# A change to a kernel

A Trainium2 kernel in raw Bass. Each change is traced through the code before it is run; then its result is given, and at the end why.

## The inputs

From the reference program:

~~~python
D_MODEL = 1024
BATCH = 1
SEQ = 128
DEPTH = 1
DEC_BATCH = 1
DEC_SEQ = 2048
PAST_LEN = 128
GRID_W = 64
D_HYENA = 512
D_RET = 512
N_RET_HEADS = 4
RET_HEAD_DIM = D_RET // N_RET_HEADS
RET_CHUNK = 128
SHORT_CONV = 3
FILTER_EMB = 33
FILTER_HIDDEN = 64
N_EXPERTS = 16
EC_CAPACITY_FACTOR = 2
D_EXPERT = 1024
ROPE_BASE = 10000.0
EPS = 1e-6
IN_COLS = 3 * D_HYENA + 4 * D_RET + 2 * D_MODEL
kernel_name = "hybrid_hyena_retention_ec_dit_step"
F32 = jnp.float32
~~~

The reference program's inputs, by name, type and shape:

~~~text
x_prompt: float32 [1, 128, 1024]
x_sample: float32 [1, 2048, 1024]
state_ret_fwd: float32 [1, 1, 4, 128, 128]
state_ret_bwd: float32 [1, 1, 4, 128, 128]
c: float32 [1, 1024]
c_ctx: float32 [1024]
w_mod: float32 [1, 1024, 6144]
b_mod: float32 [1, 6144]
norm1_g: float32 [1, 1024]
w_in: float32 [1, 1024, 5632]
hy_conv_w: float32 [1, 3, 1536]
hy_conv_b: float32 [1, 1536]
hy_f_w1: float32 [1, 33, 64]
hy_f_b1: float32 [1, 64]
hy_f_freq: float32 [1, 64]
hy_f_w2: float32 [1, 64, 64]
hy_f_b2: float32 [1, 64]
hy_f_w3: float32 [1, 64, 1024]
hy_decay: float32 [1, 1024]
hy_bias: float32 [1, 512]
ret_decay_fwd: float32 [1, 4]
ret_decay_bwd: float32 [1, 4]
ret_gn_g: float32 [1, 512]
w_hy_o: float32 [1, 512, 1024]
w_ret_o: float32 [1, 512, 1024]
w_out: float32 [1, 1024, 1024]
norm2_g: float32 [1, 1024]
w_router: float32 [1, 1024, 16]
w_e_gate: float32 [1, 16, 1024, 1024]
w_e_up: float32 [1, 16, 1024, 1024]
w_e_down: float32 [1, 16, 1024, 1024]
norm_f_g: float32 [1024]
~~~

## The kernel

This version passes the check below. Parts that the changes do not touch are left out, as marked.

~~~python
import numpy as np
import concourse.bass as bass
from concourse import mybir
from contextlib import ExitStack
F32 = mybir.dt.float32
I32 = mybir.dt.int32
BF16 = mybir.dt.bfloat16
F32R = mybir.dt.float32r
ALU = mybir.AluOpType
ACT = mybir.ActivationFunctionType
AX = mybir.AxisListType
P = 128
DM = 1024
KT = DM // P
LAT, CTX = 2048, 128
NLAT = LAT // P
NT = NLAT + 1
TOK = LAT + CTX
DH = 512
CB = DH // P
# ... lines 21 to 23 left out
N2, K1 = 32, 64
# ... lines 25 to 27 left out
class Steps:
    def __init__(self, sem, steps):
        self.sem = sem
        self.steps, self.k, self.next = list(steps), len(steps), 0
        assert len(set(self.steps)) == self.k
    def give(self, eng):
        eng.sem_inc(self.sem, 2 * self.k)
# ... lines 35 to 55 left out
    sb = lambda n, sh, dt=F32: ctx.enter_context(nc.sbuf_tensor(f"{phase}_{n}", sh, dt))
    pb = lambda n, sh: ctx.enter_context(nc.psum_tensor(f"{phase}_{n}", sh, F32))
    def sem(n):
        s["own"].append(s["stack"].enter_context(nc.semaphore(f"{phase}_{n}")))
        return s["own"][-1]
    return sb, pb, sem, lambda n, steps: Steps(sem(n), steps)
HAD = 16
def had(sp, *sems):
    for each in sems:
        for sem in each if isinstance(each, list) else [each]:
            sp.sem_inc(sem, HAD)
def retire(sp, s):
    for sem in s["last"]:
# ... lines 69 to 71 left out
def constants():
# ... lines 73 to 83 left out
    cf, ctf = position_features(np.arange(CTX, dtype=f8), CTX)
    cb, ctb = position_features(CTX - np.arange(CTX, dtype=f8), CTX)
    c["z"] = np.concatenate([np.concatenate([zf, cf], 1), np.concatenate([zb, cb], 1)], 0)
    negt = np.zeros((P, N2 + 2))
# ... lines 88 to 94 left out
    f1 = np.stack([np.cos(ph), np.sin(ph)], axis=2).reshape(P, P)
# ... lines 96 to 142 left out
    c["sel"] = (q[:, None] % 32 == np.arange(2)[None, :])
# ... lines 144 to 150 left out
def phase_filters(nc, d, s):
    CH, WB = 12, 3
    CHUNKS = [(512 * b, min(512, TOK - 512 * b)) for b in range(5)]
    NP = N2 // 2
    PARTS = {0: 5, 2: 6, 3: 7, 5: 8, 6: 9, 8: 10, 9: 11}
    ROWS = {0: 4, 2: 5, 3: 6, 4: 7, 6: 8, 7: 9, 9: 10, 10: 11}
    COLUMNS_AT = 1
# ... lines 158 to 189 stand in the diff
        ls, lc, lz, ld = sem("ld_cond"), sem("ld_mod"), sem("ld_layer1"), sem("ld_filter")
        wld = [sem(f"wmod{j}") for j in range(WB)]
# ... lines 192 to 197 left out
        PM, AM = counted("pe_mod", ["parts"]), counted("act_mod", ["parts"])
        PR, AR, GR = counted("pe_mod_row", ["row"]), counted("act_mod_row", ["row"]), counted("pool_mod_row", ["row"])
        PT, PS = counted("pe_taps", ["taps"]), counted("pe_spec", ["spec"])
# ... lines 201 to 207 stand in the diff
            def _(sp):
                had(sp, kst)
                sp.dma_start(zt[:], d["z"]).then_inc(lz, 16)
                sp.dma_start(fcol[:], d["f_col"]).then_inc(lz, 16)
                sp.wait_ge(bar, 2)
                for h, (r1, r2) in enumerate(((0, 0), (33, 64))):
                    sp.dma_start(w1[r1:r1 + 33, 64 * h:64 * h + 64], d["f_w1"]).then_inc(lz, 16)
                    sp.dma_start(w2[r2:r2 + 64, 64 * h:64 * h + 64], d["f_w2"]).then_inc(lz, 16)
                sp.dma_start(cond[:], d["cond"]).then_inc(ls, 16)
                sp.dma_start(sel[:], d["sel"]).then_inc(lc, 16)
                def chunk(t):
                    if t >= WB:
                        sp.wait_ge(PM.sem, PM.at(t - WB, "parts"))
# ... lines 221 to 223 left out
                for dst, src in ((w3, "f_w3"), (negt, "negt"), (cf, "cf"), (bias0, "hy_bias")):
                    sp.dma_start(dst[:], d[src]).then_inc(ld, 16)
                sp.dma_start(f1[:].rearrange("p a b -> p (a b)"), d["f1"]).then_inc(ld, 16)
                for n in range(2):
                    for h in range(2):
                        sp.dma_start(dec[64 * h:64 * h + 64, 3 * n, :], d["decay"][h ^ n:(h ^ n) + 1, :].partition_broadcast(64))\
                          .then_inc(ld, 16)
                    sp.dma_start(dec[:, n + 1, :], d["decay"][n:n + 1, :].partition_broadcast(P)).then_inc(ld, 16)
                sp.dma_start(bmod[:], d["b_mod"].partition_broadcast(2)).then_inc(lc, 16)
                sp.dma_start(g1n[:], d["norm1_g"]).then_inc(lc, 16)
# ... lines 234 to 236 left out
                for p in range(NP):
                    if p in PARTS and PARTS[p] + WB < CH:
                        chunk(PARTS[p] + WB)
                    if p % 2 == 1:
                        t = 2 * p + 1
                        sp.wait_ge(AS.sem, AS.at(t, "spec"))
                        sp.dma_start(d["kspec"][:, t - 3:t + 1, :], spec[:, t // 4 % 2]).then_inc(kst[t // 4 % 2], 16)
                    if p in (7, 9):
                        sp.wait_ge(PM.sem, PM.at(9 if p == 7 else 10, "parts"))
# ... lines 246 to 249 left out
                    if p == 11:
                        sp.wait_ge(PM.sem, PM.at(11, "parts"))
                        for h in range(2):
# ... lines 253 to 265 stand in the diff
                    steps.give(pe)
                def layer(n):
# ... lines 268 to 271 left out
                    w, src = (w1, zt) if n < 5 else (w2, hid1)
                    pe.matmul(pa[:, b, 0:m], w[:], src[:, at:at + m], start=True, stop=True).then_inc(*PL.inc(f"z{n}"))
                def mod_parts(t):
                    pe.wait_ge(wld[t % WB], 16 * (t // WB + 1))
                    pe.wait_ge(AM.sem, AM.at(t - 1, "parts"))
                    for k in range(KT):
                        g = 32 * (k % 4)
                        mm = pe.matmul(pm[g:g + 32, :], scond[:, k, :], wm[:, t % WB, k, :], start=(k < 4), stop=(k >= 4))
                    mm.then_inc(*PM.inc("parts"))
                def mod_row(t):
                    pe.wait_ge(AM.sem, AM.at(t, "parts"))
                    pe.wait_ge(AR.sem, AR.at(t - 1, "row"))
                    pe.matmul(pmt[0:2, :], sel[:], parts[:, t % 2, :], start=True, stop=True).then_inc(*PR.inc("row"))
                def taps_mm(p):
# ... lines 286 to 295 left out
                    else:
                        for n in range(2):
                            rows = slice(64 * n, 64 * n + 64)
                            pe.matmul(to[n], hid2[rows, LAT:TOK], w3[rows, :], start=True, stop=True).then_inc(*PT.inc("taps"))
# ... lines 300 to 325 left out
                for p in range(NP):
# ... lines 327 to 333 left out
                    if p == COLUMNS_AT:
                        pe.wait_ge(GR.sem, GR.at(3, "row"))
# ... lines 336 to 340 left out
                for r in range(2):
                    pe.wait_ge(AS.sem, AS.at(N2 - 2 + r, "spec"))
                    pe.wait_ge(VT.sem, VT.at(N2 + 1, "taps"))
# ... lines 344 to 348 left out
            def _(act):
# ... lines 350 to 353 left out
                act.activation(scond[:, :, 0:2], cond[:], ACT.Silu).then_inc(silu, 1)
                act.wait_ge(bar, 4)
                def argument(n):
# ... lines 357 to 359 left out
                    act.activation(arg[:, at:at + m], pa[:, b, 0:m], ACT.Identity,
                                   bias=fb[:, n // 5:n // 5 + 1], scale=fcol[:, 1:2]).then_inc(*AL.inc(f"a{n}"))
# ... lines 362 to 366 left out
                def envelope(t):
# ... lines 368 to 370 left out
                    act.activation(env[:, t % 4, :], dec[:, which, :], ACT.Exp, scale=negt[:, t:t + 1]).then_inc(*AE.inc("env"))
                def spectrum(t):
                    act.wait_ge(PS.sem, PS.at(t, "spec"))
                    if t < N2:
                        act.wait_ge(kst[t // 4 % 2], 16 * (t // 8) + HAD)
                        act.activation(spec[:, t // 4 % 2, t % 4, :], ps[:, t % 2, :], ACT.Copy).then_inc(*AS.inc("spec"))
                    else:
                        act.activation(cspec[:, t - N2, :], ps[:, t % 2, :], ACT.Copy).then_inc(*AS.inc("spec"))
                def mod_parts(t):
                    act.wait_ge(PM.sem, PM.at(t, "parts"))
                    act.wait_ge(PR.sem, PR.at(t - 2, "row"))
                    act.activation(parts[:, t % 2, :], pm, ACT.Copy).then_inc(*AM.inc("parts"))
                def mod_row(t):
                    act.wait_ge(PR.sem, PR.at(t, "row"))
                    act.activation(mrow[:, 512 * t:512 * t + 512], pmt[0:2, :], ACT.Copy).then_inc(*AR.inc("row"))
# ... lines 386 to 424 left out
            def _(v):
                for steps in (VL, VT):
                    steps.give(v)
                v.memset(w1[:], 0.0).then_inc(bar, 1)
                v.memset(w2[:], 0.0).then_inc(bar, 1)
                v.memset(scond[:], 0.0).then_inc(bar, 1)
                v.wait_ge(lz, 16 * 6)
                v.tensor_tensor(fb[:], fcol[:, 0:3:2], fcol[:, 1:2].broadcast_to([P, 2]), ALU.mult).then_inc(bar, 1)
# ... lines 433 to 447 left out
                def taps_of(t):
# ... lines 449 to 458 left out
                    v.tensor_tensor(taps[0:1, t % 4, :], taps[0:1, t % 4, :], bias0[:], ALU.add).then_inc(*VT.inc("taps"))
# ... lines 460 to 462 left out
                v.scalar_tensor_tensor(dec[:], dec[:], -1.0, dec[:], ALU.mult, ALU.max).then_inc(bar, 1)
# ... lines 464 to 481 left out
            def _(g):
                GR.give(g)
                g.wait_ge(lc, 16 * 4)
                for t in range(CH):
                    cut = slice(512 * t, 512 * t + 512)
                    g.wait_ge(AR.sem, AR.at(t, "row"))
                    g.tensor_tensor(mrow[:, cut], mrow[:, cut], bmod[:, cut], ALU.add).then_inc(*GR.inc("row"))
# ... lines 489 to 526 left out
    sb = lambda n, sh, dt=F32: ctx.enter_context(nc.sbuf_tensor(n, sh, dt))
    sem = lambda n: ctx.enter_context(nc.semaphore(n))
# ... lines 529 to 548 left out
def log_decays_vector(v, lg, raw, tmp, done_a, done_v):
    a, y, w, r, e = (tmp[:, n, :] for n in range(5))
    v.scalar_tensor_tensor(a, raw[:], -1.0, raw[:], ALU.mult, ALU.max).then_inc(done_v, 1)
# ... lines 552 to 565 left out
    v.scalar_tensor_tensor(lg[:], raw[:], 0.0, e, ALU.min, ALU.subtract).then_inc(done_v, 1)
# ... lines 567 to 572 left out
def phase_tokens(nc, d, s):
    with ExitStack() as ctx:
        sb, pb, sem, counted = makers(nc, ctx, s, "tokens")
# ... lines 576 to 598 left out
        raw = sb("raw", [P, 8])
        lg = s["lg"]
        tmp = sb("tmp", [P, 5, 8])
        expo = sb("expo", [P, 2])
        zeta = sb("zeta", [P, 8])
        dec = sb("dec", [P, 8])
# ... lines 605 to 611 stand in the diff
        hst = sem("st_h")
        qst = [sem(f"st_qk{h}") for h in range(2)]
        vst = [sem(f"st_v{h}") for h in range(2)]
        sst = [sem(f"st_state{h}") for h in range(2)]
        kst = [sem(f"st_kvb{h}") for h in range(2)]
        fin = sem("st_final")
# ... lines 618 to 626 left out
        LOOP = NLAT - 2
        with nc.Block() as block:
            @block.sync
            def _(sp):
                had(sp, hst, qst, vst, kst, sst)
# ... lines 632 to 637 stand in the diff
                def load_rope(t, h):
                    sp.wait_ge(VB.sem, VB.at(t - 2, "k"))
                    sp.dma_start(rope[:, h].rearrange("p a b -> p (a b)"), d["rope"][take(t, 1)])\
                      .then_inc(rld[h], 16)
                def stores(t, h, more):
                    context = isinstance(t, int) and t == NLAT
                    sp.wait_ge(AF.sem, AF.at(t, "h3"))
                    sp.wait_ge(VF.sem, VF.at(t, "h7"))
                    sp.dma_start(d["hT"][:, :, take(t * P, P)], hT[:]).then_inc(hst, 16)
                    if more:
                        load_x(t + 2, h)
                    if not context:
                        sp.wait_ge(VB.sem, VB.at(t - 1, "s3"))
                        sp.dma_start(d["state"][take(t, 1)], state[:, h, :]).then_inc(sst[h], 16)
# ... lines 652 to 654 left out
                    sp.dma_start(d["v"][take(t, 1)], vs[:, h, :]).then_inc(vst[h], 16)
                    sp.wait_ge(GB.sem, GB.at(t, "gs"))
                    sp.dma_start(d["gs"][take(t, 1)], gs[:, h, :]).then_inc(vst[h], 16)
                    sp.wait_ge(AB.sem, AB.at(t, "kT"))
                    sp.dma_start(d["qkT"][take(t, 1)], qkT[:, h].rearrange("p a b -> p (a b)")).then_inc(qst[h], 16)
                    sp.wait_ge(AB.sem, AB.at(t, "kvb"))
                    if context:
                        sp.dma_start(d["new_b"].rearrange("e p c -> p e c"),
                                     kvb[:, h, :].rearrange("p (e c) -> p e c", e=HEADS)).then_inc(kst[h], 16)
                        sp.wait_ge(VB.sem, VB.at(t, "s3"))
                        sp.dma_start(d["new_f"].rearrange("e p c -> p e c"),
                                     kvf[:].rearrange("p (e c) -> p e c", e=HEADS)).then_inc(fin, 16)
                    else:
                        sp.dma_start(d["kvb"][take(t, 1)], kvb[:, h, :]).then_inc(kst[h], 16)
# ... lines 669 to 674 left out
                sp.dma_start(state[:, 0, :], d["state_f"]).then_inc(lds, 16)
                sp.wait_ge(ldc, 48)
                sp.wait_ge(lds, 16)
                with sp.Fori(0, LOOP // 2, 1) as i:
                    for h in range(2):
                        stores(i * 2 + h, h, True)
# ... lines 681 to 694 stand in the diff
                PB.give(pe)
                def front(t, h):
# ... lines 697 to 745 left out
            def _(act):
# ... lines 747 to 749 left out
                def decays():
# ... lines 751 to 755 left out
                    act.activation(dec[:], lg[:], ACT.Exp, scale=float(P)).then_inc(cs, 1)
# ... lines 757 to 772 left out
                def turned(t, h, cond):
                    act.wait_ge(PF.sem, PF.at(t, "xT"))
                    act.wait_ge(hst, 16 * t + HAD)
# ... lines 776 to 789 left out
                def back_1(t, h, k):
                    act.wait_ge(PB.sem, PB.at(t, "v"))
                    act.wait_ge(vst[h], 32 * k + HAD)
# ... lines 793 to 797 left out
                    act.wait_ge(qst[h], 16 * k + HAD)
# ... lines 799 to 801 left out
                    act.wait_ge(kst[h], 16 * k + HAD)
# ... lines 803 to 831 left out
            def _(v):
                VF.give(v)
                VB.give(v)
                v.memset(eps[:], EPS).then_inc(cs, 1)
                def split(m):
                    n, k = PIECES[m]
                    v.wait_ge(w_act, m + 1)
                    flat = lambda a: a[:, n, k:k + 2].rearrange("p a b -> p (a b)")
                    v.tensor_tensor(flat(wl), early[:, m % EARLY], flat(wh).bitcast(F32), ALU.subtract).then_inc(w_dve, 1)
                def turned(t, h, cond):
                    v.wait_ge(PF.sem, PF.at(t, "xT"))
                    v.wait_ge(hst, 16 * t + HAD)
                    v.wait_ge(AF.sem, AF.at(t - 1, "high"))
                    for m in range(KT // 2, KT):
                        v.tensor_scalar(hT[:, m, :], tp[:, P * m:P * m + P], s["scale1"][:, m, cond:cond + 1],
                                        s["shift1"][:, m, cond:cond + 1], ALU.mult, ALU.add).then_inc(*VF.inc(f"h{m}"))
# ... lines 848 to 854 left out
                def front(t, h, cond):
                    turned(t, h, cond)
# ... lines 857 to 881 left out
                def back_2(t, h, k):
                    v.wait_ge(PB.sem, PB.at(t, "kvf"))
                    context = isinstance(t, int) and t == NLAT
                    if isinstance(t, int) and t == 0:
                        v.wait_ge(lds, 16)
                    if not context:
                        v.wait_ge(sst[1 - h], 16 * (k + h) + HAD)
# ... lines 889 to 907 left out
                v.wait_ge(ldc, 48)
# ... lines 909 to 931 left out
            def _(g):
                GB.give(g)
                g.wait_ge(cs, 4)
                g.wait_ge(ldc, 48)
# ... lines 936 to 945 left out
                with g.Fori(0, NLAT // 2, 1) as i:
                    for h in range(2):
                        back(i * 2 + h, h, i)
                back(NLAT, 0, NLAT // 2)
ZW = TOK + 4
SPANS = [(512 * b, min(512, TOK - 512 * b)) for b in range(5)]
COLUMNS = [(436 * b, min(436, TOK - 436 * b)) for b in range(5)]
def place_of(token):
    return token + 1 if token < LAT else token + 3
def phase_hyena_in(nc, d, s):
    GR = N2 // 4
    NB = len(COLUMNS)
# ... lines 958 to 972 stand in the diff
        HALF = KT // 2
        staged = [c[:, 0, :], c[:, 1, :], z[:], u[:]]
        PIECES = [(b, HALF * g) for b in range(NB) for g in range(2)]
# ... lines 976 to 987 left out
        ldc = sem("ld_hyc")
        xst = sem("st_x2")
# ... lines 990 to 995 stand in the diff
        PT, PS = counted("pe_turn", turns), counted("pe_stage", stages)
        AZ = counted("act_z", sum([zs[m] + [f"c{m}"] for m in range(3)], []))
# ... lines 998 to 1001 left out
        def bank(i, m, b):
            return ((3 * i + m) * NB + b) % 4
        def before(i, m, b):
            n = (3 * i + m) * NB + b - 4
            return n // (3 * NB), zs[n // NB % 3][n % NB]
        with nc.Block() as block:
# ... lines 1008 to 1013 stand in the diff
                    sp.wait_ge(VW.sem, VW.at(i, f"w{m - 1}") if m else VW.at(i - 1, "w2"))
                    sp.dma_start(raw[:], d["w_hy"][i, :, m]).then_inc(wld, 16)
                def store_stage(i, g):
                    sp.wait_ge(AS.sem, AS.at(i, f"S{g}"))
# ... lines 1018 to 1023 stand in the diff
                    sp.dma_start(piece(m)[0], d["hT"][:, k:k + HALF, at:at + n]).then_inc(hld[m % 4], 16)
                weights(0, 1)
                for i in range(CB):
                    weights(i, 2)
                    if i + 1 < CB:
# ... lines 1029 to 1031 left out
                    if i + 1 < CB:
                        weights(i + 1, 1)
                        sp.wait_ge(VC.sem, VC.at(i, "b2"))
                        sp.dma_start(d["x2"][i], c[:, 0, 1:ZW - 1]).then_inc(xst, 16)
                    for g in range(4, GR):
                        store_stage(i, g)
                    sp.wait_ge(VT.sem, VT.at(i, "TC"))
                    sp.dma_start(d["uctx"][:, P * i:P * i + P], uc[:]).then_inc(cst, 16)
# ... lines 1040 to 1049 stand in the diff
                    steps.give(pe)
                pe.wait_ge(ldc, 32)
                def turn(i, g):
                    if g < 2:
                        pe.wait_ge(VT.sem, VT.at(i - 1, f"T{GR - 1}" if g else "TC"))
# ... lines 1055 to 1058 left out
                    if g == GR:
                        pe.transpose(pt[:, 0, 0:P], u[:, LAT:TOK], s["ident"][:]).then_inc(*PT.inc("TC"))
# ... lines 1061 to 1065 left out
                def stage(i, g):
                    pe.wait_ge(VT.sem, VT.at(i, f"T{g}"))
                    pe.wait_ge(AS.sem, AS.at(i, f"S{g - 1}") if g else AS.at(i - 1, f"S{GR - 1}"))
                    for r in range(2):
                        rows = slice(K1 * r, K1 * r + K1)
                        mm = pe.matmul(ps[:, r, 0:256], f1[rows, P * r:P * r + P], ut[rows, g % 2, :], start=True, stop=True)
# ... lines 1072 to 1076 left out
                for i in range(CB):
                    for m in range(3):
                        slot = (3 * i + m) % 2
                        pe.wait_ge(VW.sem, VW.at(i, f"w{m}"))
                        for b, (at, n) in enumerate(COLUMNS):
                            if (3 * i + m) * NB + b >= 4:
# ... lines 1083 to 1096 left out
                for k in range(5, GR + 1):
                    transform(CB - 1, k)
            @block.scalar
            def _(act):
# ... lines 1101 to 1106 stand in the diff
                    act.wait_ge(PZ.sem, PZ.at(i, "z04") if m == 2 else PZ.at(i - 1, zs[m + 1][4]))
                    act.activation(wh[:, slot].rearrange("p a b -> p (a b)"), raw[:].rearrange("p a b -> p (a b)"),
                                   ACT.Copy).then_inc(*AW.inc(f"w{m}"))
                def spectrum(i, g):
                    act.wait_ge(PS.sem, PS.at(i, f"S{g}"))
                    act.wait_ge(ust[g % 2], 16 * (i * (GR // 2) + g // 2) + HAD)
# ... lines 1113 to 1130 left out
                for i in range(CB):
                    for m in range(3):
# ... lines 1133 to 1136 left out
                        for b in range(NB):
                            for half in range(2):
# ... lines 1139 to 1141 left out
                                if k and (m == 2 or i) and (m, b, half) != (2, NB - 1, 1):
                                    spectrum(i if m == 2 else i - 1, k - 1)
                        act.wait_ge(AZ.sem, AZ.at(i, zs[m][NB - 1]))
                        if m == 0:
                            act.wait_ge(xst, i * 16 + HAD)
# ... lines 1147 to 1149 left out
                        act.activation(c[:, m % 2, 1:ZW - 1], z[:, 1:ZW - 1], ACT.Identity,
                                       bias=conv[:, i:i + 1, m, 3], scale=conv[:, i:i + 1, m, 1]).then_inc(*AZ.inc(f"c{m}"))
                    spectrum(i, 3)
                for g in range(4, GR):
                    spectrum(CB - 1, g)
            @block.vector
            def _(v):
# ... lines 1157 to 1162 stand in the diff
                    flat = lambda a: a.rearrange("p a b -> p (a b)")
                    v.tensor_tensor(flat(wl[:, slot]), flat(raw[:]), flat(wh[:, slot]).bitcast(F32), ALU.subtract)\
                     .then_inc(*VW.inc(f"w{m}"))
                def turned(i, g):
                    if g == GR:
                        v.wait_ge(PT.sem, PT.at(i, "TC"))
                        v.wait_ge(cst, 16 * i + HAD)
# ... lines 1170 to 1172 left out
                    v.wait_ge(PS.sem, PS.at(i, f"S{g - 2}") if g >= 2 else PS.at(i - 1, f"S{g + GR - 2}"))
                    v.tensor_copy(ut[:, g % 2, :], pt[:, g % 2, 0:256]).then_inc(*VT.inc(f"T{g}"))
                def convolve(i, m):
                    v.wait_ge(AZ.sem, AZ.at(i, f"c{m}"))
                    for step, (tap, off) in (("a", (0, 0)), ("b", (2, 2))):
                        if step == "b":
                            v.wait_ge(VC.sem, VC.at(i, f"a{m}"))
                        v.scalar_tensor_tensor(c[:, m % 2, 1:ZW - 1], z[:, off:off + ZW - 2],
                                               conv[:, i:i + 1, m, tap], c[:, m % 2, 1:ZW - 1],
# ... lines 1182 to 1216 left out
def phase_middle(nc, d, s):
    SL = 4
    ROUNDS = NLAT + 1
# ... lines 1220 to 1223 left out
    with ExitStack() as ctx:
        sb, pb, sem, counted = makers(nc, ctx, s, "middle")
# ... lines 1226 to 1234 left out
        x2 = sb("x2", [P, 2, LAT])
# ... lines 1236 to 1238 left out
        cf = sb("cfx", [P, 512])
# ... lines 1240 to 1254 left out
        dec = sb("dec5", [P, 8])
# ... lines 1256 to 1260 left out
        on = sb("on", [P, 2, 512])
# ... lines 1262 to 1267 left out
        py, pcr, pcy = bank[:, 0:4, :], bank[:, 0:2, :], bank[:, 4, :]
# ... lines 1269 to 1275 left out
        ldx, stx = sem("ld_context"), sem("st_context")
        ldq = [sem(f"ld_q{h}") for h in range(2)]
        sty = [sem(f"st_y{h}") for h in range(2)]
# ... lines 1279 to 1281 left out
        ldc = sem("ld_c5")
        ld = [sem(f"ld_chunk{m}") for m in range(SL)]
        st = [sem(f"st_yret{h}") for h in range(2)]
# ... lines 1285 to 1295 left out
        with nc.Block() as block:
            @block.sync
            def _(sp):
# ... lines 1299 to 1309 left out
                def load(r):
# ... lines 1311 to 1318 left out
                    if r != NLAT:
                        sp.dma_start(sf[:, m], d["state"][take(t, 1)]).then_inc(ld[m], 16)
                        sp.dma_start(kvb[:, m], d["kvb"][take(t, 1)]).then_inc(ld[m], 16)
                def load_x2(i):
                    if i >= 2:
                        sp.wait_ge(VH.sem, VH.at(i - 2, "y3"))
                    sp.dma_start(x2[:, i % 2, :], d["x2"][take(i, 1), :, 0:LAT]).then_inc(ldq[i % 2], 16)
                def load_q(i):
                    if i >= 2:
                        sp.wait_ge(PH.sem, PH.at(i - 2, "y3"))
                    sp.dma_start(qall[:, i % 2], d["qspec"][:, :, take(i * P, P)]).then_inc(ldq[i % 2], 16)
# ... lines 1330 to 1335 stand in the diff
                sp.dma_start(back_state[:, 0, :], d["state_b"]).then_inc(ldc, 16)
                load(0)
                load_pair(2)
# ... lines 1339 to 1344 stand in the diff
                    sp.dma_start(dst, src).then_inc(ldx, 16)
                for r in range(ROUNDS):
# ... lines 1347 to 1350 left out
                    if r + 3 < ROUNDS:
                        load(r + 3)
                    if r == DONE:
                        load_x2(0)
                        load_x2(1)
                        for h in range(2):
                            sp.wait_ge(stp[h], 16 * PAIRS // 2 + HAD)
                        load_q(0)
                        load_q(1)
                    if r == DONE + 2:
                        sp.wait_ge(cdv, 7)
                        sp.dma_start(d["yhy"][:, :, LAT:TOK], yc[:]).then_inc(stx, 16)
                    if r in TURNS:
                        i = TURNS[r]
                        if i + 2 < CB:
                            load_q(i + 2)
# ... lines 1367 to 1376 stand in the diff
                    steps.give(pe)
                def front(t):
# ... lines 1379 to 1403 left out
                def scores(r):
                    m = r % SL
                    pe.wait_ge(ld[m], 80 * (r // SL) + (48 if r == NLAT else 80))
# ... lines 1407 to 1443 left out
                pe.wait_ge(ldc, 32)
# ... lines 1445 to 1479 left out
            def _(act):
# ... lines 1481 to 1487 left out
                def back(t):
                    act.wait_ge(stp[t % 2], 16 * (t // 2) + HAD)
# ... lines 1490 to 1498 left out
                def copy(r):
                    h = r % 2
                    act.wait_ge(PY.sem, PY.at(r, "yT"))
                    act.wait_ge(st[h], 16 * (r // 2) + HAD)
                    act.activation(yT[:, h].rearrange("p a b -> p (a b)"), pY[:], ACT.Copy).then_inc(*AY.inc("yT"))
                    act.wait_ge(AY.sem, AY.at(r, "yT"))
                    act.dma_start(d["yret"][:, :, take(chunk(r) * P, P)], yT[:, h]).then_inc(st[h], 16)
                front(0)
                act.wait_ge(ldc, 32)
                act.activation(dec[:], lg[:], ACT.Exp, scale=float(P)).then_inc(cs, 1)
# ... lines 1509 to 1528 left out
            def _(v):
# ... lines 1530 to 1543 left out
                def moments(r):
                    h = r % 2
                    v.wait_ge(PO.sem, PO.at(r, "o"))
                    for e in range(HEADS):
                        v.bn_stats(stats[:, h, e, :], pO[:, P * e:P * e + P]).then_inc(*VB.inc(f"st{e}"))
# ... lines 1549 to 1564 left out
                def hyena(i, groups):
# ... lines 1566 to 1568 left out
                    v.wait_ge(sty[h], 16 * (i // 2) + HAD)
                    for g in groups:
                        v.wait_ge(PH.sem, PH.at(i, f"y{g}"))
                        v.tensor_tensor(by_n2(yh[:, h, :])[:, 8 * g:8 * g + 8, :],
                                        py[:, g, :].rearrange("p (b a) -> p b a", a=K1),
                                        by_n2(x2[:, h, :])[:, 8 * g:8 * g + 8, :], ALU.mult).then_inc(*VH.inc(f"y{g}"))
                product(0)
                v.wait_ge(ldc, 32)
# ... lines 1577 to 1620 left out
            def _(g):
# ... lines 1622 to 1624 left out
                g.wait_ge(ldc, 32)
                def front(r):
                    m, h = r % SL, r % 2
                    g.wait_ge(ld[m], 80 * (r // SL) + (48 if r == NLAT else 80))
# ... lines 1629 to 1632 left out
                def state(r):
# ... lines 1634 to 1637 left out
                    g.tensor_tensor(heads(back_state[:, 1 - h, :]), heads(back_state[:, h, :]),
                                    dec[:, 4:8].unsqueeze(2).broadcast_to([P, HEADS, P]), ALU.mult).then_inc(*GB.inc("decay"))
# ... lines 1640 to 1643 left out
                for r in range(NLAT):
                    front(r + 1)
                    state(r)
BLOCKS = [(436 * b, min(436, TOK - 436 * b)) for b in range(5)]
def phase_merge(nc, d, s):
    HC = KT // 2
    NB, BW = len(BLOCKS), BLOCKS[0][1]
# ... lines 1651 to 1668 stand in the diff
        pg = pb("pg", [P, 2, 2, 512])
        py = pb("py6", [P, 2, 2, 512])
# ... lines 1671 to 1674 left out
        st = [sem(f"st_m{h}") for h in range(2)]
# ... lines 1676 to 1685 left out
        with nc.Block() as block:
            @block.sync
            def _(sp):
                had(sp, st)
# ... lines 1690 to 1694 left out
                def load_y(r, k):
                    at, n = BLOCKS[r % NB]
# ... lines 1697 to 1699 left out
                    sp.dma_start(y[:, k % 2, :, 0:n], d["yret" if k >= 2 else "yhy"][:, rows:rows + 2, at:at + n])\
                      .then_inc(yld[k % 2], 16)
                def gate_columns(c, j):
                    if c:
                        sp.wait_ge(g_dve, 2 * c - 1 + j)
                    sp.dma_start(raw[:, j], d["w_gates"][:, :, DM * j + P * c:DM * j + P * c + P]).then_inc(gld[j], 16)
                def projections(c):
                    if c:
                        sp.wait_ge(y_dve, c)
                    for j, src in enumerate(("w_hy_o", "w_ret_o")):
                        sp.dma_start(yraw[:, j], d[src][:, :, P * c:P * c + P]).then_inc(wld, 16)
                gate_columns(0, 0)
                load_h(0, 0)
                load_h(0, 1)
# ... lines 1714 to 1719 stand in the diff
                for c in range(1, HC):
                    for j in range(2):
# ... lines 1722 to 1726 left out
                for r in range(ROUNDS):
                    half, (at, n) = r // NB, BLOCKS[r % NB]
# ... lines 1729 to 1731 left out
                    if r + 1 < ROUNDS:
# ... lines 1733 to 1736 left out
                    if r == NB - 2:
# ... lines 1738 to 1740 left out
                    for c in range(HC):
                        if r == NB - 1 and c + 1 < HC:
# ... lines 1743 to 1746 left out
                        sp.wait_ge(VS.sem, VS.at(r, f"m{c}"))
                        sp.dma_start(d["merged"][:, HC * half + c, at:at + n], m[:, c % 2, 0:n]).then_inc(st[c % 2], 16)
# ... lines 1749 to 1756 stand in the diff
                def body(r, half, n):
                    for c in range(HC):
# ... lines 1759 to 1770 left out
                        for j in range(2):
                            pe.wait_ge(VS.sem, last(VS, r, "ab"[j], c))
                            for q in range(CB):
                                if c == 0 and q % 2 == 0:
                                    pe.wait_ge(VY.sem, VY.at(r, f"y{2 * j + q // 2}"))
                                mm = product(pe, py[:, p, j, 0:n], (yh[:, c, j, q, :], yl[:, c, j, q, :]),
                                             (vh[:, CB * j + q, 0:n], vl[:, CB * j + q, 0:n]), q == 0, q == CB - 1)
# ... lines 1778 to 1783 left out
            def _(act):
# ... lines 1785 to 1791 left out
                def split_y(r, k):
# ... lines 1793 to 1795 left out
                    act.activation(vh[:, 2 * k:2 * k + 2, 0:n], y[:, k % 2, :, 0:n], ACT.Copy).then_inc(*AY.inc(f"y{k}"))
# ... lines 1797 to 1847 left out
            def _(v):
# ... lines 1849 to 1886 left out
                for r in range(ROUNDS):
# ... lines 1888 to 1891 left out
                    for c in range(HC):
# ... lines 1893 to 1906 left out
                        v.wait_ge(st[p], r * 32 + (16 * (c // 2) + HAD))
# ... lines 1908 to 1920 left out
def phase_out(nc, d, s):
    LOOP = NLAT - 2
    with ExitStack() as ctx:
        sb, pb, sem, counted = makers(nc, ctx, s, "out")
# ... lines 1925 to 1951 left out
        ldw, lds = sem("ld_w6"), sem("ld_seg")
# ... lines 1953 to 1957 left out
        xst = [sem(f"st_x{h}") for h in range(2)]
# ... lines 1959 to 1961 left out
        PB, PQ, PR = counted("pe_turn", ["hT"]), counted("pe_router_parts", ["q"]), counted("pe_router", ["r"])
        AF, VF = counted("act_m", ["high"]), counted("dve_m", ["low"])
        AB, AQ, AR = counted("act_rows", ["sq", "std", "hT"]), counted("act_router_parts", ["q"]), counted("act_router", ["ex"])
# ... lines 1965 to 1968 left out
        with nc.Block() as block:
            @block.sync
            def _(sp):
                had(sp, xst, rst)
# ... lines 1973 to 1975 left out
                def load_x(t, h, k):
                    sp.wait_ge(VB.sem, VB.at(t - 2, "h2a"))
                    sp.wait_ge(xst[h], 16 * k + HAD)
                    sp.dma_start(x[:, h, :], d["xs"][take(t, 1)]).then_inc(ld[h], 16)
                def stores(t, h, k, more):
# ... lines 1981 to 1984 left out
                    sp.dma_start(d["xacc"][take(at, P), :], x[:, h, :]).then_inc(xst[h], 16)
                    if more:
                        load_x(t + 2, h, k + 1)
                def store_row(t, h):
# ... lines 1989 to 1997 stand in the diff
                sp.dma_start(fold[:], d["fold"]).then_inc(ldw, 16)
                sp.dma_start(gn[:], d["norm2_g"].partition_broadcast(P)).then_inc(ldw, 16)
                for n in range(2):
                    for dst, col in ((gate, 2), (shift, 3), (scale, 4)):
                        sp.dma_start(dst[:, n, :], d["mod"][n:n + 1, DM * col:DM * col + DM].partition_broadcast(P))\
# ... lines 2003 to 2006 left out
                sp.dma_start(seg[:], d["seg"]).then_inc(lds, 16)
# ... lines 2008 to 2021 left out
            def _(pe):
# ... lines 2023 to 2045 left out
                def parts(t, h):
# ... lines 2047 to 2076 left out
            def _(act):
# ... lines 2078 to 2098 left out
                def parts(t, h):
# ... lines 2100 to 2130 left out
                act.wait_ge(lds, 16)
                act.activation(s["seg"][:], seg[:], ACT.Copy)
            @block.vector
            def _(v):
# ... lines 2135 to 2160 left out
                def norm(t, h, k, n):
                    v.wait_ge(AB.sem, AB.at(t, "std"))
                    v.reciprocal(ssq[:, h:h + 1], ssq[:, h:h + 1]).then_inc(*VB.inc("rstd"))
                    if slot(t, h) < 2:
                        v.wait_ge(rst[h], 16 * k + HAD)
# ... lines 2166 to 2217 left out
STAGES = {"gu": 4, "d": KT}
# ... lines 2219 to 2224 left out
def phase_experts(nc, d, s):
    DIGITS = 15
    with ExitStack() as ctx:
        sb, pb, sem, counted = makers(nc, ctx, s, "experts")
        raw = {kind: sb(f"w_raw_{kind}", [P, STAGES[kind], DM]) for kind in STAGES}
# ... lines 2230 to 2277 left out
        def first(n):
            at, m = GROUPS[n]
            return bank[:, 2 * n:2 * n + 2, :].rearrange("p a b -> p (a b)")[:, 0:KT * m].rearrange("p (k c) -> p k c", c=m)
        ldc, stored = sem("ld_c9"), sem("stored_by_out")
# ... lines 2282 to 2340 left out
        with nc.Block() as block:
            @block.sync
            def _(sp):
                for each, value in s["open"]:
                    sp.wait_ge(each, value)
                sp.sem_inc(stored, 1)
                for dst, src in ((caps[:], d["caps"]), (slot[:], d["slot"])):
                    sp.dma_start(dst, src).then_inc(ldc, 16)
# ... lines 2349 to 2366 left out
            def _(pe):
# ... lines 2368 to 2421 left out
                def down(e, f):
                    w, j = f % RINGS["d"], f % 2
                    high, low = wh["d"], wl["d"]
                    first, last = f == 0, f == KT - 1
# ... lines 2426 to 2559 left out
            def _(v):
# ... lines 2561 to 2586 left out
                parts = lambda a, n: a[:, 0:2, :] if n == 0 else a[:, 2, :]
# ... lines 2588 to 2639 left out
                v.tensor_tensor(tie[:], tie[:], over[:], ALU.add).then_inc(*R1.inc("sel"))
# ... lines 2641 to 2899 left out
~~~

## The check

Each version is built for the chip and then run in the instruction-level simulator with its race detector on. The run must end, and the outputs must be finite and agree with the reference within bounds. A version can fail by a data race, a semaphore race, a deadlock, NaN or inf, wrong values, a read of memory that it has not written, or a refusal by the build. The simulator fills memory that was never written with NaN and refuses most reads of bytes that still belong to an earlier tile.

## Change 1, to the kernel above

~~~diff
--- before.py
+++ after.py
@@ -158,32 +158,32 @@
     with ExitStack() as ctx:
         sb, pb, sem, counted = makers(nc, ctx, s, "filters")
         wm = sb("wm", [P, WB, KT, 512])
-        cond = sb("cond", [P, KT, 2])
-        scond = sb("scond", [P, KT, 32])
-        sel = sb("sel", [P, 2])
-        bmod = sb("bmod", [2, 6 * DM])
-        g1n = sb("g1n", [P, KT])
-        parts = sb("parts", [P, 2, 512])
-        mrow = sb("mrow", [2, 6 * DM])
-        zt = sb("zt", [66, TOK])
-        w1 = sb("w1", [66, P])
-        w2 = sb("w2", [P, P])
-        fcol = sb("fcol", [P, 3])
-        fb = sb("fb", [P, 2])
-        w3 = sb("w3", [P, DH])
-        dec = sb("dec", [P, 4, DH])
-        negt = sb("negt", [P, N2 + 2])
-        bias0 = sb("bias0", [1, DH])
-        f1 = sb("f1", [P, 2, P])
-        cf = sb("cf", [P, 512])
         arg = sb("arg", [P, TOK])
         rnd = sb("rnd", [P, TOK])
         hid1 = sb("hid1", [P, TOK])
         hid2 = sb("hid2", [P, TOK])
         env = sb("env", [P, 4, DH])
         taps = sb("taps", [P, 4, DH])
+        zt = sb("zt", [66, TOK])
+        dec = sb("dec", [P, 4, DH])
+        w1 = sb("w1", [66, P])
+        w2 = sb("w2", [P, P])
+        w3 = sb("w3", [P, DH])
+        fcol = sb("fcol", [P, 3])
+        fb = sb("fb", [P, 2])
+        negt = sb("negt", [P, N2 + 2])
+        cond = sb("cond", [P, KT, 2])
+        scond = sb("scond", [P, KT, 32])
+        parts = sb("parts", [P, 2, 512])
+        cf = sb("cf", [P, 512])
+        mrow = sb("mrow", [2, 6 * DM])
         spec = sb("spec", [P, 2, 4, DH])
         cspec = sb("cspec", [P, 2, DH])
+        sel = sb("sel", [P, 2])
+        bmod = sb("bmod", [2, 6 * DM])
+        g1n = sb("g1n", [P, KT])
+        bias0 = sb("bias0", [1, DH])
+        f1 = sb("f1", [P, 2, P])
         bank = pb("bank1", [P, 8, 512])
         pa, pt, ps = bank[:, 0:5, :], [bank[:, 0, :], bank[:, 1, :], bank[:, 4, :], bank[:, 5, :]], bank[:, 2:4, :]
         pm, pmt = bank[:, 6, :], bank[:, 7, :]
@@ -201,7 +201,7 @@
         AE, AS = counted("act_env", ["env"]), counted("act_spec", ["spec"])
         VT = counted("dve_taps", ["taps"])
         kst = [sem(f"st_kspec{h}") for h in range(2)]
-        outs = sem("mod_out")
+        mod_out, cst = sem("st_mod"), sem("st_cspec")
         cleared, biased = sem("taps_cleared"), sem("taps_unbiased")
         with nc.Block() as block:
             @block.sync
@@ -253,13 +253,11 @@
                             sp.dma_start(s["x_early"][:, h, :], d["xs"][take(h, 1)]).then_inc(s["ld_x_early"][h], 16)
                             sp.dma_start(s["rope_early"][:, h, :], d["rope"][take(h, 1)]).then_inc(s["ld_rope_early"][h], 16)
                 sp.wait_ge(GR.sem, GR.at(CH - 1, "row"))
-                sp.dma_start(d["mod"], mrow[:]).then_inc(outs, 16)
+                sp.dma_start(d["mod"], mrow[:]).then_inc(mod_out, 16)
                 sp.wait_ge(AS.sem, AS.at(N2 + 1, "spec"))
-                sp.dma_start(d["cspec"].rearrange("a p c -> p a c"), cspec[:]).then_inc(outs, 16)
+                sp.dma_start(d["cspec"].rearrange("a p c -> p a c"), cspec[:]).then_inc(cst, 16)
                 retire(sp, s)
-                for h in range(2):
-                    sp.wait_ge(kst[h], 16 * 4 + HAD)
-                sp.wait_ge(outs, 32)
+                s["st_kspec"], s["st_mod"], s["st_cspec"] = kst, mod_out, cst
             @block.tensor
             def _(pe):
                 for steps in (PL, PM, PR, PT, PS):
@@ -605,7 +603,7 @@
         tp = pb("tp", [P, KT * P])
         pq = [pb(f"p{n}", [P, 512]) for n in "qkvg"]
         qt = [pb(f"pt{n}", [P, 512]) for n in "qk"]
-        ldc, lds = sem("ld_c"), sem("ld_state")
+        ldc, lds, filters_stored = sem("ld_c"), sem("ld_state"), sem("filters_stored")
         early, ldw = s["w_early"], s["ld_w_early"]
         w_act, w_dve = sem("w_high_ready"), sem("w_split")
         xld, rld = s["ld_x_early"], s["ld_rope_early"]
@@ -632,6 +630,11 @@
                 sp.dma_start(raw[:], d["ret_decay"].partition_broadcast(P)).then_inc(ldc, 16)
                 sp.dma_start(expo[:], d["expo"]).then_inc(ldc, 16)
                 sp.dma_start(gn[:], d["ret_gn_g"].partition_broadcast(P)).then_inc(ldc, 16)
+                for h in range(2):
+                    sp.wait_ge(s["st_kspec"][h], 16 * 4 + HAD)
+                sp.wait_ge(s["st_mod"], 16)
+                sp.wait_ge(s["st_cspec"], 16)
+                sp.sem_inc(filters_stored, 1)
                 def load_x(t, h):
                     sp.wait_ge(AF.sem, AF.at(t - 2, "xn"))
                     sp.dma_start(x[:, h, :], d["xs"][take(t, 1)]).then_inc(xld[h], 16)
@@ -681,14 +684,7 @@
                 for t in range(LOOP, NT):
                     stores(t, t % 2, t + 2 < NT)
                 retire(sp, s)
-                for h in range(2):
-                    rounds = (NT + 1 - h) // 2
-                    sp.wait_ge(qst[h], 16 * rounds + HAD)
-                    sp.wait_ge(vst[h], 32 * rounds + HAD)
-                    sp.wait_ge(kst[h], 16 * rounds + HAD)
-                    sp.wait_ge(sst[h], 16 * (NLAT // 2) + HAD)
-                sp.wait_ge(hst, 16 * NT + HAD)
-                sp.wait_ge(fin, 16)
+                s["st_h"], s["st_qk"], s["st_v"], s["st_kvb"], s["st_state"], s["st_final"] = hst, qst, vst, kst, sst, fin
             @block.tensor
             def _(pe):
                 PF.give(pe)
@@ -958,15 +954,15 @@
     with ExitStack() as ctx:
         sb, pb, sem, counted = makers(nc, ctx, s, "hyin")
         hh = sb("hT_high", [P, KT, TOK], F32R)
+        c = sb("c", [P, 2, ZW])
+        z = sb("z", [P, ZW])
+        u = sb("u", [P, TOK])
+        raw = sb("w_hy", [P, KT, P])
+        f1 = sb("f1u", [P, 2 * P])
+        conv = sb("conv", [P, CB, 3, 4])
         hl = sb("hT_low", [P, KT, TOK], F32R)
-        raw = sb("w_hy", [P, KT, P])
         wh = sb("w_high", [P, 2, KT, P], F32R)
         wl = sb("w_low", [P, 2, KT, P], F32R)
-        conv = sb("conv", [P, CB, 3, 4])
-        z = sb("z", [P, ZW])
-        c = sb("c", [P, 2, ZW])
-        u = sb("u", [P, TOK])
-        f1 = sb("f1u", [P, 2 * P])
         ut = sb("ut", [P, 2, 256])
         us = sb("us", [P, 2, 4, P])
         uc = sb("uc", [P, P])
@@ -990,6 +986,7 @@
         ust = [sem(f"st_u{h}") for h in range(2)]
         cst = sem("st_uctx")
         pads = sem("pads")
+        tokens_stored = sem("tokens_stored")
         zs = [[f"z{m}{b}" for b in range(NB)] for m in range(3)]
         turns, stages = [f"T{g}" for g in range(GR)] + ["TC"], [f"S{g}" for g in range(GR)]
         PZ = counted("pe_z", sum(zs, []))
@@ -1008,6 +1005,7 @@
             @block.sync
             def _(sp):
                 had(sp, xst, cst, ust)
+                sp.wait_ge(s["st_h"], 16 * NT + HAD)
                 sp.dma_start(conv[:], d["conv"].rearrange("i p z k -> p i z k")).then_inc(ldc, 16)
                 sp.dma_start(f1[:], d["f1u"]).then_inc(ldc, 16)
                 def weights(i, m):
@@ -1018,6 +1016,15 @@
                     sp.dma_start(d["uspec"][:, 4 * g:4 * g + 4, P * i:P * i + P], us[:, g % 2]).then_inc(ust[g % 2], 16)
                 weights(0, 0)
                 for m, (b, k) in enumerate(PIECES):
+                    if m == 4:
+                        for h in range(2):
+                            rounds = (NT + 1 - h) // 2
+                            sp.wait_ge(s["st_qk"][h], 16 * rounds + HAD)
+                            sp.wait_ge(s["st_v"][h], 32 * rounds + HAD)
+                            sp.wait_ge(s["st_kvb"][h], 16 * rounds + HAD)
+                            sp.wait_ge(s["st_state"][h], 16 * (NLAT // 2) + HAD)
+                        sp.wait_ge(s["st_final"], 16)
+                        sp.sem_inc(tokens_stored, 2)
                     if m >= 4:
                         sp.wait_ge(h_dve, m - 3)
                     at, n = COLUMNS[b]
@@ -1040,10 +1047,8 @@
                 sp.wait_ge(VC.sem, VC.at(CB - 1, "b2"))
                 sp.dma_start(d["x2"][CB - 1], c[:, 0, 1:ZW - 1]).then_inc(xst, 16)
                 retire(sp, s)
-                sp.wait_ge(xst, 16 * CB + HAD)
-                sp.wait_ge(cst, 16 * CB + HAD)
-                for h in range(2):
-                    sp.wait_ge(ust[h], 16 * CB * GR // 2 + HAD)
+                s["st_x2"], s["st_uctx"], s["st_u"] = xst, cst, ust
+                s["st_counts"] = {"x2": 16 * CB + HAD, "uctx": 16 * CB + HAD, "u": 16 * CB * GR // 2 + HAD}
             @block.tensor
             def _(pe):
                 for steps in (PZ, PT, PS):
@@ -1101,6 +1106,7 @@
                 for steps in (AZ, AS, AW):
                     steps.give(act)
                 act.wait_ge(ldc, 32)
+                act.wait_ge(tokens_stored, 2)
                 def split(i, m):
                     slot = (3 * i + m) % 2
                     act.wait_ge(wld, i * 48 + 16 * (m + 1))
@@ -1157,6 +1163,7 @@
                 for steps in (VC, VT, VW):
                     steps.give(v)
                 v.wait_ge(ldc, 32)
+                v.wait_ge(tokens_stored, 2)
                 def split(i, m):
                     slot = (3 * i + m) % 2
                     v.wait_ge(AW.sem, AW.at(i, f"w{m}"))
@@ -1330,6 +1337,9 @@
                 def store_y(i):
                     sp.wait_ge(VH.sem, VH.at(i, "y3"))
                     sp.dma_start(d["yhy"][:, take(i, 1), 0:LAT], yh[:, i % 2, :]).then_inc(sty[i % 2], 16)
+                for h in range(2):
+                    sp.wait_ge(s["st_u"][h], s["st_counts"]["u"])
+                sp.wait_ge(s["st_uctx"], s["st_counts"]["uctx"])
                 load_pair(0)
                 load_pair(1)
                 sp.dma_start(dist[:].rearrange("p a b -> p (a b)"), d["dist"]).then_inc(ldc, 16)
@@ -1339,6 +1349,7 @@
                 load_pair(3)
                 load(1)
                 load(2)
+                sp.wait_ge(s["st_x2"], s["st_counts"]["x2"])
                 for dst, src in ((uc[:], d["uctx"]), (kc[:], d["cspec"].rearrange("a p c -> p a c")), (cf[:], d["cf"]),
                                  (ci[:], d["ci"]), (f2[:], d["f2"]),
                                  (xc[:], d["x2"][:, :, LAT + 2:LAT + 2 + CTX].rearrange("i p c -> p i c"))):
@@ -1367,10 +1378,8 @@
                             load_x2(i + 2)
                         store_y(i)
                 retire(sp, s)
-                sp.wait_ge(stx, 16)
-                for h in range(2):
-                    sp.wait_ge(sty[h], 16 * CB // 2 + HAD)
-                    sp.wait_ge(st[h], 16 * ((ROUNDS + 1 - h) // 2) + HAD)
+                s["st_context"], s["st_y"], s["st_yret"] = stx, sty, st
+                s["st_counts"] = {"y": 16 * CB // 2 + HAD, "yret": [16 * ((ROUNDS + 1 - h) // 2) + HAD for h in range(2)]}
             @block.tensor
             def _(pe):
                 for steps in (PS, PB, PF, PO, PY, PH):
@@ -1651,18 +1660,18 @@
     ROUNDS = 2 * NB
     with ExitStack() as ctx:
         sb, pb, sem, counted = makers(nc, ctx, s, "merge")
+        y = sb("y6", [P, 2, 2, BW])
+        vh = sb("y_high", [P, 2 * CB, BW], F32R)
+        vl = sb("y_low", [P, 2 * CB, BW], F32R)
+        yraw = sb("w_y", [P, 2, CB, P])
         raw = sb("w_gates", [P, 2, KT, P])
         wh = sb("w_gates_high", [P, HC, 2, KT, P], F32R)
         wl = sb("w_gates_low", [P, HC, 2, KT, P], F32R)
-        yraw = sb("w_y", [P, 2, CB, P])
         yh = sb("w_y_high", [P, HC, 2, CB, P], F32R)
         yl = sb("w_y_low", [P, HC, 2, CB, P], F32R)
         hT = sb("hT6", [P, 4, 2, BW])
         hh = sb("hT_high", [P, KT, BW], F32R)
         hl = sb("hT_low", [P, KT, BW], F32R)
-        y = sb("y6", [P, 2, 2, BW])
-        vh = sb("y_high", [P, 2 * CB, BW], F32R)
-        vl = sb("y_low", [P, 2 * CB, BW], F32R)
         gate = sb("gate", [P, 2, 2, BW])
         part = sb("part", [P, 2, BW])
         m = sb("m6", [P, 2, BW])
@@ -1714,6 +1723,10 @@
                 gate_columns(0, 1)
                 load_h(0, 2)
                 load_h(0, 3)
+                sp.wait_ge(s["st_context"], 16)
+                for h in range(2):
+                    sp.wait_ge(s["st_y"][h], s["st_counts"]["y"])
+                    sp.wait_ge(s["st_yret"][h], s["st_counts"]["yret"][h])
                 projections(0)
                 load_y(0, 0)
                 load_y(0, 1)
@@ -1749,8 +1762,7 @@
                     if r == NB - 1:
                         projections(KT - 1)
                 retire(sp, s)
-                for h in range(2):
-                    sp.wait_ge(st[h], 16 * ROUNDS * HC // 2 + HAD)
+                s["st_m"], s["st_counts"] = st, {"first": 16 * (NB + 1) * HC // 2 + HAD, "m": 16 * ROUNDS * HC // 2 + HAD}
             @block.tensor
             def _(pe):
                 PS.give(pe)
@@ -1989,9 +2001,13 @@
                     at = t * P if isinstance(t, int) else sp.snap(t * P)
                     sp.wait_ge(VR.sem, VR.at(t, "row"))
                     sp.dma_start(d["h2"][take(at, P), :], row[:, slot(t, h), :]).then_inc(rst[h], 16)
+                for h in range(2):
+                    sp.wait_ge(s["st_m"][h], s["st_counts"]["first"])
                 load(0, 0, 0)
                 for j, (c, k) in enumerate(PIECES):
                     sp.dma_start(w[:, k:k + 2, c:c + 512], d["w_out"][:, k:k + 2, c:c + 512]).then_inc(wld[j], 16)
+                for h in range(2):
+                    sp.wait_ge(s["st_m"][h], s["st_counts"]["m"])
                 load(1, 1, P)
                 sp.wait_ge(cw, 1)
                 sp.dma_start(wr[:, :, 0:NE], d["w_router"]).then_inc(ldw, 16)
~~~

### Trace

1. The hunks, in order.
- Filters allocation: same shapes, new order.
- Filters semaphores: `outs` becomes `mod_out` and `cst`.
- Filters tail: the waits on `kst` and `outs` go; the semaphores are handed on in `s`.
- Tokens: new semaphore `filters_stored`. SP waits for the filter stores after the three `ldc` loads, then does `sp.sem_inc(filters_stored, 1)`. The tail waits go.
- Hyena_in: new order of buffers; `st_h` wait at the start, the other tokens waits at `m == 4`, `sp.sem_inc(tokens_stored, 2)`, waits on scalar and vector; tail waits go.
- Middle: waits on `st_u`, `st_uctx`, `st_x2`; tail waits go.
- Merge: new order; waits on middle's stores before `projections(0)`; tail waits go.
- Out: waits on `st_m` at "first" and "m".

2. Are the handed-on counts right? `kst[h]`: stores run at odd p, t = 3, 7, ..., 31, which is 8 stores, 4 per half. With HAD that is 80, and the wait is `16 * 4 + HAD` = 80. `mod_out` and `cst` each get one store, 16. In tokens, NT = 17: half 0 has 9 rounds, half 1 has 8; `sst` has 8 each; these are the old expressions. The counts agree.

3. Can "first" in out be met too early? HC = 4 and each round adds two stores per half, so rounds 0 to 5 give 12 stores, 192 + 16 = 208. Round 5 is half 1 of block 0, so columns 0 to 435 of all eight rows are complete, which covers token tile 0. Could a later store's engines fill the count, as the Trainium skill warns in its DMA page for two DMAs on one semaphore? Vector does `v.wait_ge(st[p], r * 32 + (16 * (c // 2) + HAD))` before reusing `m[:, p]`, so at most one store per half is in flight. The count is unambiguous. `load(1, 1, P)` comes after the "m" wait.

4. DRAM order. `hT` is read by hyena_in after `st_h` at 288. `uspec`, `uctx` and `x2` are read in middle after their waits; `load_x2(0)` comes later on SP still. `yret` and `yhy` are read in merge after `st_y`, `st_yret` and `st_context`. `kspec`, `cspec` and `mod` were waited on by SP in tokens, before SP reaches the later phases. No DRAM reader in print precedes its wait.

5. Could hyena_in deadlock? SP issues `weights(0, 0)` on credit from `steps.give(v)`, which precedes `v.wait_ge(tokens_stored, 2)`. Pieces 0 to 3 go into the four staged buffers with no `h_dve` wait. At m = 4 SP waits only on DMAs of tokens, then gives 2. Scalar and vector proceed and `h_dve` rises. No cycle.

6. Hyena_in's SBUF before `tokens_stored`: SP writes `conv`, `f1`, `raw`, `c`, `z` and `u`. After `hh` (8 * 2176 * 4 = 69,632 B) these occupy 69,632 to about 109,800 of the phase's space. Whether a tokens buffer with an open store lies there depends on the left-out allocations of lines 576 to 598. Scalar and vector, the writers of `hh`, `hl`, `wh` and `wl`, are held by waits. That is a closed design as far as printed.

7. Middle, merge and out. Merge's `y`, `vh`, `vl` and `yraw` now take the first 6,976 + 13,952 + 13,952 + 8,192 = 43,072 B, and their loads come after the middle waits, so engine writes to them follow by data. Merge's `m6` lies at about 201,900 B, near the top, while out loads at its start. Middle's and out's layouts are left out, so their overlaps cannot be settled.

8. Tokens is the remaining boundary. What is still being read when tokens starts? The stores of `mrow`, `spec` and `cspec`. In the new filters order: `wm` 49,152; four [P, TOK] buffers to 83,968; `env` and `taps` to 100,352; `zt` to 109,056; `dec` to 117,248; the small ones, `parts` and `cf` to about 127,700. So `mrow` is about 127,700 to 152,300, `spec` to 168,700, `cspec` to 172,800. The last `kspec` store and the `cspec` store are issued at the end of filters, and issuing is not completion.

9. Who in tokens is held until those stores have landed? SP is, by its own waits. The semaphore made for the others is `filters_stored`. It is a new name, so any wait on it must be an added line. The diff's added lines contain its creation and `sp.sem_inc(filters_stored, 1)`, and no `wait_ge(filters_stored, ...)` on any engine. The hunk offsets (605 to 603, 632 to 630, 681 to 684, 958 to 954) leave no room for an unseen insertion. Compare `tokens_stored`, which has both an increment and two waits.

10. Does something else order the engines behind SP's waits? `ldc` does not: all three of its loads are issued before the waits. `had(sp, hst, qst, vst, kst, sst)` also comes before them. `v.memset(eps[:], EPS)` has no wait. `w_early`, `x_early` and `rope_early` are loaded by filters, so the first weight splits and the statistics of token tiles 0 and 1 need nothing that SP gives after its waits in this phase. `lds` is after the waits, but only `back_2` at t = 0 needs it. Later weight pieces may be loaded by SP after the waits; those lines (669 to 674) are left out, and they would order the later work only.

11. Do the unheld writes hit the 127,700 to 172,800 range? The high and low weights of tokens are by the column counts about 65,536 B each, so 131,072 together, and with the work tiles they must extend across that range. Writers are, among others, scalar and vector in the early splits, and scalar in normalised x. `raw`, `tmp`, `expo`, `zeta` and `dec` are allocated late in the phase, after the big ones. SP itself also loads `raw`, `expo` and `gn` before its waits. The exact addresses are left out, so the overlap is likely, not proven. The removed filters tail waits were the former order, and no printed line replaces them for the early writes of scalar and vector.

12. Forecast. Counts, DRAM order and the cycle check close. The fault to expect first is in tokens: a compute engine writes SBUF that a filter store is still reading, because `filters_stored` is raised and never waited on. The race detector would report that as a data race. A pass remains possible if the left-out layout keeps every early tokens write below `mrow` or above `cspec`, with later writes ordered through SP's weight loads.

Verdict before the run: it fails with a data race (chance of passing: 35 in 100).

### Result

The version failed with a data race.

~~~text
RaceCondition: Single-core race (core 0)
WRITE(tokens_w_low) without proper synchronization with prior op READ(filters_mrow) that updates filters_st_mod to 16, but this WRITE only waited on filters_st_mod >= 0. The prior op is SDMA packets on HWDGE queue of SP (qSPDynamicHW) engines 0,1 (#54 on engine 0).
Prior Instruction I-133 :  SP DMACopy wait:S[filters_pool_mod_row]>=14 out=[dt.float32@scratch_mod_set:[[6144, 2], [1, 6144]]] in=[dt.float32@filters_mrow_set:[[6144, 2], [1, 6144]]] queue=qSPDynamicHW mode=Copy oob_is_err=True cce_op=AluOpType.bypass single_packet=False ant_dge_precooked=True  update:S[filters_st_mod]+=16
Current Instruction I-2585 : DVE TensorTensor wait:S[tokens_w_high_ready]>=4 out=[dt.float32r@tokens_w_low_set+3072:[[16384, 128], [1, 1024]]] in=[dt.float32@w_early_49_set+3072:[[8192, 128], [1, 1024]], dt.float32@tokens_w_high_set+3072:[[16384, 128], [1, 1024]]] op=AluOpType.subtract  update:S[tokens_w_split]++1
~~~

## Trying a fix

Step 9 found it: no engine waits on `filters_stored`. `filters_st_mod` >= 0 is that missing wait; `tokens_w_high_ready` >= 4 is `split(3)`, which orders DVE behind ACT, but not behind the `mod` store. Its `w_low` write at +3072 meets `mrow`, and nothing orders it behind the `mod` store's read.

~~~diff
--- before.py
+++ after.py
@@ -830,4 +830,5 @@
                 VB.give(v)
                 v.memset(eps[:], EPS).then_inc(cs, 1)
+                v.wait_ge(filters_stored, 1)
                 def split(m):
                     n, k = PIECES[m]
~~~

Piece 3 meeting `mrow` while pieces 0 to 2 passed puts `w_low` at about 111,400 to 115,500 B; its 65,536 B then cover `mrow`, `spec` and `cspec`. Only DVE writes it, so one wait should suffice. SP raises the count after waiting on DMAs alone, so no cycle arises. The risk is a later race hidden until now, in middle, merge or out, whose layouts are partly left out. Chance of passing: 77 in 100.

The patched version passed the check.

The pass confirms that Vector lacked a wait on `filters_stored`; the patched version was not run on a chip. The patch cures the race but orders more than needed: by the forecast's own layout, pieces 0 to 2 end below `mrow`, yet they now wait too, so their overlap with the filter stores is given up. That layout and "Only DVE writes it" rest partly on left-out lines. No other printed place needs mending.

## Why change 1 failed

The rule is on the Trainium skill's DMA page: only the full completion count shows that a DMA has finished. Before the change, the wait on `outs` held SP at the tail of filters, and likely with it the end of the block, which would keep every write of tokens behind the finished store. A chip has the same unordered read and write, so harm is possible; not run.

The trace in hindsight. The forecast of the trace was right. Steps 9 to 11 decided it, and step 11 named early weight splits on Vector as writers.

Step 7 is false in "8,192 B" for `yraw`: 2 * 4 * 128 * 4 is 4,096. Its total "43,072 B" is therefore 38,976, and `m6` "at about 201,900 B" starts at 197,792.

Step 11 rested its overlap on left-out addresses. The message settles that overlap for `w_low` on `mrow`, and its row step of 16384 elements confirms 65,536 B for each of the two weights. The patched version's pass reports no further fault at the later boundaries, which steps 6 and 7 left open because of unseen layouts.

To carry over. When a phase's closing waits on its stores move into the next phase and a new semaphore is raised there, check that each engine that writes bytes which those stores read waits on that semaphore, or is otherwise ordered behind the completion of those stores, before its first such write.
